# A change to a kernel

A Trainium2 kernel in raw Bass. Each change is traced through the code before it is run; then its result is given, and at the end why.

## The inputs

From the reference program:

~~~python
D_MODEL = 1024
BATCH = 1
SEQ = 256
DEPTH = 2
DEC_BATCH = 8
DEC_SEQ = 8
PAST_LEN = 1024
PAGE_SIZE = 128
BRANCH_W = 512
N_BRANCH = 4
A_HEADS = 4
A_DK = 128
A_DV = 128
B_HEADS = 8
B_Q_RANK = 384
B_KV_RANK = 256
B_NOPE = 64
B_ROPE = 32
B_VDIM = 64
C_CH = 512
C_WIDTH = 31
D_HEADS = 4
D_DK = 128
D_DV = 128
FFN_HIDDEN = -(-8 * D_MODEL // (3 * 256)) * 256
CHUNK = 128
Q_BLOCK = 128
ROPE_BASE = 10000.0
LN_EPS = 1e-5
RMS_EPS = 1e-6
DEEPNORM_ALPHA = (2 * DEPTH) ** 0.25
DEEPNORM_BETA = (8 * DEPTH) ** -0.25
CACHE_W = B_KV_RANK + B_ROPE
IN_SIZES = (A_HEADS * A_DK, A_HEADS * A_DK, A_HEADS * A_DV, A_HEADS * A_DV, A_HEADS, A_HEADS,
            B_Q_RANK, B_KV_RANK, B_ROPE,
            2 * C_CH,
            D_HEADS * D_DK, D_HEADS * D_DK, D_HEADS * D_DV, D_HEADS * D_DV,
            N_BRANCH * D_MODEL)
IN_OFFSETS = tuple(int(o) for o in np.cumsum(IN_SIZES)[:-1])
N_IN = int(sum(IN_SIZES))
A_F_OFFSET = IN_OFFSETS[4]
~~~

The reference program's inputs, by name, type and shape:

~~~text
x_prompt: float32 [1, 256, 1024]
x_sample: float32 [8, 8, 1024]
cache_mla: float32 [2, 80, 128, 288]
state_mlstm_C: float32 [2, 8, 4, 128, 128]
state_mlstm_n: float32 [2, 8, 4, 128]
state_mlstm_m: float32 [2, 8, 4]
state_conv: float32 [2, 8, 30, 512]
state_ret: float32 [2, 8, 4, 128, 128]
page_table: int32 [8, 8]
c_prompt: float32 [1, 1024]
c_sample: float32 [8, 1024]
w_ada: float32 [2, 1024, 6144]
b_ada: float32 [2, 6144]
w_in: float32 [2, 1024, 9896]
b_in: float32 [2, 9896]
mla_q_norm: float32 [2, 384]
mla_w_uq: float32 [2, 384, 768]
mla_kv_norm: float32 [2, 256]
mla_w_uk: float32 [2, 256, 8, 64]
mla_w_uv: float32 [2, 256, 8, 64]
conv_w: float32 [2, 31, 512]
conv_b: float32 [2, 512]
conv_ln_g: float32 [2, 512]
conv_ln_b: float32 [2, 512]
w_branch: float32 [2, 4, 512, 1024]
w_out: float32 [2, 1024, 1024]
ln1_g: float32 [2, 1024]
ln1_b: float32 [2, 1024]
w_ffn1: float32 [2, 1024, 2816]
w_ffn3: float32 [2, 1024, 2816]
w_ffn2: float32 [2, 2816, 1024]
ln2_g: float32 [2, 1024]
ln2_b: float32 [2, 1024]
~~~

## The kernel

This version passes the check below. Parts that the changes do not touch are left out, as marked.

~~~python
from contextlib import ExitStack
import numpy as np
import concourse.bass as bass
from concourse import mybir
from concourse.alu_op_type import AluOpType as ALU
F32 = mybir.dt.float32
F32R = mybir.dt.float32r
I32 = mybir.dt.int32
ACT = mybir.ActivationFunctionType
AX = mybir.AxisListType.X
P = 128
D_MODEL, SEQ, DEPTH, NB, TS, PAST, PAGE = 1024, 256, 2, 8, 8, 1024, 128
NS = NB * TS
T = SEQ + NS
KC = D_MODEL // P
H = 4
BH, NOPE, ROPE, VD = 8, 64, 32, 64
QR, KVR = 384, 256
# ... lines 19 to 24 left out
LN_EPS, RMS_EPS = 1e-5, 1e-6
QSCALE = P ** -0.5
BSCALE = (NOPE + ROPE) ** -0.5
# ... lines 28 to 37 left out
for _n, _w in (("aq", 512), ("ak", 512), ("av", 512), ("ao", 512), ("ai", 4), ("af", 4), ("bq", QR), ("bkv", KVR),
               ("bkr", ROPE), ("ca", CCH), ("cg", CCH), ("dq", 512), ("dk", 512), ("dv", 512), ("dg", 512),
               ("gates", 4 * D_MODEL)):
# ... lines 41 to 51 stand in the diff
    for _h in (0, 4):
        BLOCKS += [("in", f"g{_n}_{_h}", f"g{_n}_{_h + 1}"), ("in", f"g{_n}_{_h + 2}", f"g{_n}_{_h + 3}"), ("branch", _n, _h)]
# ... lines 54 to 61 left out
BLOCKS += [("in", "g1_6", "g1_7")]
BLOCKS += [("branch", 1, 0), ("branch", 1, 4)]
FFN = [("ffn", j) for j in range(FT)] + [("ffn2", i) for i in range(11)]
BLOCKS += [("out", i) for i in range(4)] + FFN[:1] + [("ada", 20)] + FFN[1:2] + [("ada", 23)] + FFN[2:] + STAGED
# ... lines 66 to 76 stand in the diff
        if _more and _b[0] == "ffn2" and _b[1] - 1 in ADA_BEHIND:
            ORDER.append((_l + 1, ("ada", ADA_BEHIND[_b[1] - 1])))
    if _more:
        ORDER += [(_l + 1, ("ada", 8)), (_l + 1, ("in", "small", "kv0")), (_l + 1, ("ada", 9))]
# ... lines 81 to 86 left out
SM = {}
# ... lines 88 to 91 left out
NSM = _at
# ... lines 93 to 101 left out
def constants():
# ... lines 103 to 153 left out
    c["eps"] = np.tile(np.array([[LN_EPS, RMS_EPS, 1.0, 0.0]], f), (P, 1))
# ... lines 155 to 163 left out
class Counts:
    def __init__(self, nc, ctx, known):
        self.nc, self.ctx, self.known = nc, ctx, known
        self.sems, self.value, self.total = {}, {}, {}
        self.waited, self.last = {}, {}
        self.layer = 0
# ... lines 170 to 173 left out
    def ev(self, name, label, by=1, layer=None):
        key = name, self.layer if layer is None else layer, label
        self.total[name] = self.total.get(name, 0) + by
        assert key not in self.value, key
        self.value[key] = self.total[name]
        self.last[name.split("_")[0]] = (name, self.total[name])
        return self.sem(name), by
    def at(self, name, label, layer=None):
        return self.sem(name), self.known[name, self.layer if layer is None else layer, label] if self.known else 1
    def times(self, name, each, layer=None):
        return self.sem(name), each * ((self.layer if layer is None else layer) + 1)
def decoder_program(nc, a, known):
    ctx = ExitStack()
    with ctx:
# ... lines 188 to 193 left out
        C = Counts(nc, ctx, known)
        ev, at, times = C.ev, C.at, C.times
# ... lines 196 to 201 left out
        def cs(name):
            o, n = CAT[name]
            return const[:, o:o + n]
        ident, gather = cs("ident"), cs("gather")
        ones = cs("causal")[:, P:2 * P]
        smallw = sb("smallw", [P, NSM])
# ... lines 208 to 229 left out
        stats = sb("stats", [P, 128])
# ... lines 231 to 253 left out
        grow = part(6 * T, dict(r=6, t=T), "r t", start=hh0)[0:4]
# ... lines 255 to 297 left out
        banks = {}
# ... lines 299 to 302 left out
        def landed(eng, block, layer=None):
# ... lines 304 to 313 left out
        with nc.Block() as block:
            block_end = {}
            @block.tensor
            def _(pe):
                zi, mi, turned = [0], [0], [0] * DEPTH
                zfree, mfree = [None] * 3, [None] * 4
                def bank(kind, name, freed_by, layer=None):
                    layer = C.layer if layer is None else layer
                    i, frees, tiles = (zi, zfree, zps) if kind == "z" else (mi, mfree, mps)
                    n = i[0] % len(tiles)
                    i[0] += 1
                    if frees[n]:
                        pe.wait_ge(*at(*frees[n]))
                    frees[n] = (*freed_by, layer)
                    banks[layer, name] = tiles[n]
                    return tiles[n]
                def weights(want, layer=None):
                    g = landed(pe, want, layer)
                    return g, ring[:, g % RING, :]
                def last_use(g, sem, name, layer=None):
                    block_end[g] = (sem, name, C.layer if layer is None else layer)
                for C.layer in range(DEPTH):
# ... lines 336 to 421 left out
                    def in_tiles(names, free, first=False, fill=(None, None)):
                        q = SPLIT.index(("in",) + names)
                        n, _ = weights(("in",) + names)
                        if first and C.layer:
                            opening_pair(q, n, names, free)
                            last_use(n, "pe_z", names[1])
                            return
                        for j, name in enumerate(names):
                            if first and j == 0:
                                opening_tile(q, n, name, free[j])
                            else:
                                split_tile(q, n, j, name, free[j], uhi, ulo)
                            if j == 1:
                                last_use(n, "pe_z", name)
                            if fill[j]:
                                fill[j]()
                    def turn(p, layer=None):
# ... lines 439 to 445 stand in the diff
                    def condition(i, layer, ks=range(KC)):
                        if ("ada", i) in STAGED:
                            pe.wait_ge(*times("in_staged", 16 * len(STAGED), layer))
                            n, w = None, staged["ada", i]
                        else:
                            n, w = weights(("ada", i), layer)
                        ps = banks[layer, ("ada", i)] if ks.start else bank("m" if layer and i < 8 or i >= 22 else "z", ("ada", i), ("act_mod", i), layer)
                        for k in ks:
                            g = 32 * (k % 4)
                            last = nc.tensor.matmul(ps[g:g + 32, 0:256], siluc[:, k, :], w[:, k * 256:(k + 1) * 256], start=k < 4, stop=k >= 4)
                        if ks.stop < KC:
                            return
                        last.then_inc(*ev("pe_z", ("ada", i), layer=layer))
                        if n is not None:
                            last_use(n, "pe_z", ("ada", i), layer)
                    def ada(a0, a1, through=True, layer=None):
                        layer = C.layer if layer is None else layer
                        for i in range(a0, a1):
                            condition(i, layer)
                            if i % 2 == 0 and turned[layer] < i:
                                turn(i // 2 - 1, layer)
                        if through:
                            turn(a1 // 2 - 1, layer)
# ... lines 469 to 481 left out
                    group("m", "kr_swap", ("dve_b", "kr t2"), [(cs("swapB")[64:96, 64:96], krz[64:96, :])], lambda ps: ps[64:96, 0:T])
                    pe.wait_ge(*at("act_b", ("sq", 1)))
                    group("m", "rms_kv", ("act_b", "std kv"), [(ones, sq5[:, k, :]) for k in range(2)])
                    def rms_bq():
# ... lines 486 to 495 stand in the diff
                    last_use(n, "pe_z", ("uq", 5))
                    pe.wait_ge(*at("dve_b", ("ckv", 1)))
                    ps = bank("m", "ckvT", ("act_q", "ckvtok"))
# ... lines 499 to 508 left out
                    pe.wait_ge(*times("in_wuv", 16))
# ... lines 510 to 521 left out
                    def prompt_scores(h):
                        if h == 0:
                            pe.wait_ge(*at("dve_q", "qpes"))
                            pe.wait_ge(*at("pool_k", "kpe all"))
                            pe.wait_ge(*at("dve_q", ("kodd", 3)))
                        for i in range(2):
                            group("m", ("ps", h, i), ("dve_pa", ("s", h, i)), [(q96[0:96, h, i * P:(i + 1) * P], k96[0:96, h, 0:(i + 1) * P])],
                                  lambda ps: ps[:, 0:(i + 1) * P])
                    def prompt_values(h):
                        for i in range(2):
                            pe.wait_ge(*at("dve_pa", ("norm", h, i)))
                            ps = bank("m", ("ppT", h, i), ("act_pa", ("ppT", h, i)))
                            for k in range(i + 1):
                                last = nc.tensor.transpose(ps[:, k * P:(k + 1) * P], pp[:, i, k * P:(k + 1) * P], ident)
                            last.then_inc(*ev("pe_m", ("ppT", h, i)))
                    def prompt_out(h):
                        if h == 0:
                            pe.wait_ge(*at("act_q", ("vlat", 1)))
                        o = 64 * (h % 2)
                        ps = bank("m", ("po", h), ("act_pa", ("yb", h)))
                        pe.wait_ge(*at("act_pa", ("ppT", h, 1)))
                        s = ppT[:, h % 2, :]
                        nc.tensor.matmul(ps[o:o + 64, 0:SEQ], vlat[:, 0, h * VD:(h + 1) * VD], s[:, 0:SEQ], start=True, stop=False)
                        nc.tensor.matmul(ps[o:o + 64, P:SEQ], vlat[:, 1, h * VD:(h + 1) * VD], s[:, SEQ:SEQ + P], start=False,
# ... lines 546 to 565 stand in the diff
                            if t == 0:
                                pe.wait_ge(*at("dve_dk" if X == "d" and s == "k" else f"act_{X}", (X + s, 3)))
                            ps = bank("m", (X, s + "T", t), (f"act_{X}t" if s == "k" else f"dve_{X}t", (s, t)))
# ... lines 569 to 571 left out
                    def scores(X, h):
                        if h == 0:
                            pe.wait_ge(*at("dve_a" if X == "a" else "dve_dk", (X + "q", 3)))
# ... lines 575 to 781 left out
                        def go():
                            if b >= 1:
                                sample_back(b - 1)
                            if b < NB:
                                sample_turn(b)
                            if b == CONV_NORM:
                                channel_sum("conv var", sqc, 4, ("act_cy", ("sq", 3)), ("act_cy", "std"))
                        return go
                    def at_the_end(b):
                        def go():
                            if b < NB:
                                sample_values(b)
                            else:
                                sample_out()
# ... lines 796 to 812 left out
                        return nc.tensor.matmul(banks[C.layer, ("strips", which)][g:g + 32, 0:T], ones[:, 0:32], u[:, k, :], start=k < 4, stop=k >= 4)
# ... lines 814 to 906 left out
                    def early_sums(j):
# ... lines 908 to 915 left out
                        elif j == 11:
                            pe.wait_ge(*at("act_n", ("strips", 2)))
                            group("m", ("mean", 2), ("dve_r", ("mu", 2, KC - 2)), [(gather, std[:])])
                    def last_sums():
# ... lines 920 to 933 stand in the diff
                            i = d * FT + j
# ... lines 935 to 954 left out
            def _(sp):
# ... lines 956 to 995 left out
                for g, (C.layer, b_) in enumerate(ORDER):
# ... lines 997 to 1012 left out
                    if b_ == ("ffn", 1):
                        sp.wait_ge(*times("out_rows", 32))
                        sp.wait_ge(*times("out_m", 16))
                        sp.wait_ge(*times("out_conv", 32))
                        sp.wait_ge(*times("out_state_ap", 16))
                        sp.wait_ge(*times("out_state_a", 16))
                        sp.wait_ge(*times("out_state_dp", 16))
                        sp.wait_ge(*times("out_state_d", 16))
                    if b_ == ("ffn", 15) and C.layer + 1 < DEPTH:
                        sp.wait_ge(*at("dve_r", ("x", 1, KC - 1)))
                        load_small(C.layer + 1)
# ... lines 1024 to 1030 stand in the diff
                        sp.wait_ge(*at("dve_b", "kpe"))
                        sp.dma_start(of(dram("o_rows_c"), "p c t"), ckv[:]).then_inc(C.sem("out_rows"), 16)
                        sp.dma_start(of(dram("o_rows_k"), "p t"), kpe[64:96, :]).then_inc(C.sem("out_rows"), 16)
                    if BLOCKS[n] == ("in", "cg3", "ca3"):
                        sp.wait_ge(*at("pe_m", ("po", BH - 1)))
                        sp.dma_start(ucs[:, :, :, 0:CW - 1], of(dram("hist"), "p j b t")).then_inc(C.sem("in_hist"), 16)
                    if BLOCKS[n] == ("in", "dq2", "dq3"):
                        sp.wait_ge(*at("act_ac", 1))
                        sp.dma_start(of(dram("o_cn_p"), "p h d"), cnp).then_inc(C.sem("out_state_ap"), 16)
                        sp.wait_ge(*at("dve_g", "mout"))
# ... lines 1041 to 1077 left out
            def _(act):
                for C.layer in range(DEPTH):
                    def go(sem, label, out, in_, func, **kw):
                        in_turn(act, "act")
                        return nc.scalar.activation(out, in_, func, **kw).then_inc(*ev(sem, label))
# ... lines 1083 to 1088 left out
                    def ada(a0, a1, layer=None):
                        layer = C.layer if layer is None else layer
                        for i in range(a0, a1):
                            act.wait_ge(*at("pe_z", ("ada", i), layer))
                            if i >= 2:
                                act.wait_ge(*at("pe_m", ("adaT", i // 2 - 1), layer))
                            elif layer:
                                act.wait_ge(*at("pe_m", ("adaT", 11), layer - 1))
                            in_turn(act, "act")
                            nc.scalar.activation(rowb[:, i % 2, :], banks[layer, ("ada", i)][:, 0:256], ACT.Copy).then_inc(*ev("act_mod", i, layer=layer))
# ... lines 1099 to 1114 left out
                    def after(name, *halves):
                        high(1 + [q for q, b in enumerate(SPLIT) if name in b[1:]][0], halves)
# ... lines 1117 to 1123 left out
                    if C.layer == 0:
                        for first in (0, KC // 2):
                            for n, i in enumerate(ADA_FIRST):
                                if n // 4 == first // 4:
# ... lines 1128 to 1131 left out
                                    nc.scalar.activation(rowb[:, i % 2, :], banks[0, ("ada", i)][:, 0:256], ACT.Copy).then_inc(*ev("act_mod", i))
# ... lines 1133 to 1143 left out
                    else:
                        act.wait_ge(*at("dve_u", "sc"))
                        for k in range(KC):
                            act.wait_ge(*at("dve_r", ("xn", 2, k), C.layer - 1))
                            prompt_high(k)
                            if k % (KC // 2) == KC // 2 - 1:
# ... lines 1150 to 1155 stand in the diff
                    act.wait_ge(pre["pre_const"], 16)
                    after("small", 0)
                    after("kv0", 1)
                    for i, name in enumerate(("kv0", "kv1", "bq0", "bq1", "bq2")):
                        if i >= 1:
                            after(name, (i + 1) % 2)
                        ps = z(name)
                        go("act_b", ("z", i), ckv[:, i, :] if i < 2 else bqz[:, i - 2, :], ps[:, 0:T], ACT.Identity, bias=sw(name))
# ... lines 1164 to 1173 stand in the diff
                        go("act_q", ("qr", r), qr[:, r, :], z(("uq", 4 + r))[:, 0:T], ACT.Copy)
                    go("act_q", "ckvtok", ckvtok[0:NS, :], m("ckvT")[0:NS, 0:KVR], ACT.Copy)
                    for j in range(4):
                        go("act_q", ("keven", j), k96[0:64, 2 * j, :], z(("kn", j))[0:64, 0:SEQ], ACT.Copy)
# ... lines 1178 to 1187 stand in the diff
                            go("act_pa", ("e", h, i), pp[:, i, 0:(i + 1) * P], pp[:, i, 0:(i + 1) * P], ACT.Exp,
                               bias=stats[:, 4 + i:5 + i], scale=BSCALE, accum_out=stats[:, 8 + i:9 + i])
                    def prompt_turned(h):
                        if h >= 2:
                            act.wait_ge(*at("pe_m", ("po", h - 2)))
                        go("act_pa", ("ppT", h, 0), ppT[:, h % 2, 0:P], m(("ppT", h, 0))[:, 0:P], ACT.Copy)
                        go("act_pa", ("ppT", h, 1), ppT[:, h % 2, P:3 * P], m(("ppT", h, 1))[:, 0:2 * P], ACT.Copy)
                    def prompt_y(h):
                        o = 64 * (h % 2)
# ... lines 1197 to 1228 stand in the diff
                        go("act_g", ("exp", t), col4[0:tn, t, 32:100], ps[0:tn, 32:100], ACT.Exp)
                    go("act_g", "wint", wint[:].rearrange("p h t -> p (h t)"), m("wint")[:, 0:H * NS], ACT.Exp)
# ... lines 1231 to 1242 left out
                    def head_norm(X, t):
                        tn = TOK[t][1]
                        act.wait_ge(*at(f"dve_{X}h", ("offset", t)))
                        for h in (2, 3):
                            go(f"act_{X}h", ("n", t, h), hh[0:tn, t, h, :], hh[0:tn, t, h, :], ACT.Identity,
                               bias=stats[0:tn, 32 + 8 * t + 2 * h:33 + 8 * t + 2 * h], scale=stats[0:tn, 64 + 4 * t + h:65 + 4 * t + h])
# ... lines 1249 to 1253 left out
                    def pair_keys(X, p):
                        if p == 0:
                            act.wait_ge(*at(f"pool_{X}k", 2))
                        if p >= 2:
                            act.wait_ge(*at("pe_m", (X, "cs", p - 2 + NB // 2, 1)))
                        elif X == "d":
                            act.wait_ge(*at("pe_m", ("a", "cs", NB - 2 + p, 1)))
                        go(f"act_{X}m", p, kmb[0:NS, p % 2, :], ktok[0:NS, 2].rearrange("p h d -> p (h d)"), ACT.Identity,
                           scale=cs("pairs")[0:NS, p:p + 1])
# ... lines 1263 to 1273 stand in the diff
                    after("dk0", 0)
                    decay(3)
                    after("dk1", 1)
# ... lines 1277 to 1305 left out
                    def gates(n, half, count=4, follow=True):
                        for i in range(half, half + count):
                            if follow:
                                after(f"g{n}_{i}", i % 2)
                            if n == GATE_ORDER[3]:
                                dst = acc[:, i, :]
                            else:
                                k = gate_seq.index((n, i))
                                dst = gt[:, k % 4, :]
                                if k >= 4:
                                    act.wait_ge(*at("dve_br", gate_seq[k - 4]))
                                elif k == 0:
                                    act.wait_ge(*times("out_conv", 32))
                            go("act_gt", (n, i), dst, z(f"g{n}_{i}")[:, 0:T], ACT.Sigmoid, bias=sw(f"g{n}_{i}"))
# ... lines 1320 to 1333 left out
                    gates(3, 1, 1)
# ... lines 1335 to 1341 stand in the diff
                            act.wait_ge(*at("dve_c", ("mu", j)))
# ... lines 1343 to 1345 left out
                    def conv_silu():
                        for j in range(4):
                            act.wait_ge(*at("dve_c", ("xn", j)))
                            go("act_cy", j, y[:, 2, j, :], y[:, 2, j, :], ACT.Silu, bias=sw("clb", j), scale=sw("clg", j))
                    def sample_exp(b):
# ... lines 1351 to 1356 left out
                        go("act_s", ("e", b, 1), pb[0:NS, r, 512:576], pb[0:NS, r, 512:576], ACT.Exp,
                           bias=stats[0:NS, 100 + r:101 + r], scale=BSCALE, accum_out=stats[0:NS, 105 + 2 * r:106 + 2 * r])
# ... lines 1359 to 1454 left out
                    def normed_high(k):
                        act.wait_ge(*at("dve_r", ("xn", 1, k)))
                        nc.scalar.activation(xhi[:, k, 0:SEQ], x[:, k, 0:SEQ], ACT.Identity, bias=mod[:, 24 + k, 0:1],
                                             scale=mod[:, 32 + k, 0:1]).then_inc(*ev("act_x", k))
# ... lines 1459 to 1472 left out
                    for k in range(KC // 2, KC):
                        nc.scalar.activation(acc[:, k, 0:SEQ], x[:, k, 0:SEQ], ACT.Identity, bias=mod[:, 24 + k, 0:1],
                                             scale=mod[:, 32 + k, 0:1]).then_inc(*ev("act_x", ("value", k)))
# ... lines 1476 to 1502 left out
                    go("act_n", ("sq", 2, KC - 1), acc[:, KC - 1, :], u[:, KC - 1, :], ACT.Square)
# ... lines 1504 to 1515 stand in the diff
                            act.wait_ge(*at("dve_r", ("xn", 2, k)))
                            nc.scalar.activation(x[:, k, :], u[:, k, :], ACT.Identity, bias=sw("ln2b", k)).then_inc(*ev("act_n", ("x", 2, k)))
            @block.vector
            def _(dve):
                for C.layer in range(DEPTH):
                    def V():
                        in_turn(dve, "dve")
                        return nc.vector
# ... lines 1524 to 1531 left out
                    def ada(a0, a1, layer=None):
                        layer = C.layer if layer is None else layer
                        dve.wait_ge(*times("in_small", 16, layer))
# ... lines 1535 to 1543 stand in the diff
                            return v[:, :, 1:9].rearrange("p k (b t) -> p k b t", t=1).to_broadcast([P, KC // 2, NB, TS])
                        samples = taps_ps[:, :].rearrange("p (k t) -> p k t", k=KC)
                        for first in (0, KC // 2):
# ... lines 1547 to 1551 left out
                            dve.wait_ge(*at("dve_mod", 2 * p + 5))
# ... lines 1553 to 1608 left out
                    V().tensor_scalar_add(grow[:, 5, :], ps[32:36, 0:T], sw("small")[32:36]).then_inc(*ev("dve_s", "f"))
                    V().tensor_scalar_add(krz[64:96, :], ps[64:96, 0:T], sw("small")[64:96]).then_inc(*ev("dve_s", "kr"))
                    dve.wait_ge(*at("dve_s", "f"))
                    V().scalar_tensor_tensor(out=grow[:, 1, :], in0=grow[:, 5, :], scalar=-1.0, in1=grow[:, 5, :], op0=ALU.mult, op1=ALU.max).then_inc(*ev("dve_g", "abs"))
                    dve.wait_ge(*at("dve_s", "kr"))
                    V().tensor_tensor(kpe[64:96, :], krz[64:96, :], cs("cosB")[64:96, :], ALU.mult).then_inc(*ev("dve_b", "kr t1"))
                    V().tensor_tensor(krz[64:96, :], m("kr_swap")[64:96, 0:T], cs("sinB")[64:96, :], ALU.mult).then_inc(*ev("dve_b", "kr t2"))
# ... lines 1616 to 1624 left out
                    V().reciprocal(tmp[:, 1, :], tmp[:, 0, :]).then_inc(*ev("dve_b", "r bq"))
                    dve.wait_ge(*at("dve_b", "r bq"))
# ... lines 1627 to 1632 stand in the diff
                        V().tensor_copy(q96[0:64, 2 * j + 1, :], ps[64:128, 0:T]).then_inc(*ev("dve_q", ("odd", j)))
                    for j in range(4):
# ... lines 1635 to 1637 left out
                    for r in range(2):
                        dve.wait_ge(*at("act_q", ("qr", r)))
                        ps = m(("qr_swap", r))
                        V().tensor_tensor(tmp[:, 1, :], ps[:, 0:T], cs("sinB"), ALU.mult).then_inc(*ev("dve_q", ("t2", r)))
                        V().tensor_tensor(tmp[:, 0, :], qr[:, r, :], cs("cosB"), ALU.mult).then_inc(*ev("dve_q", ("t1", r)))
# ... lines 1643 to 1646 left out
                    for c in range(2):
                        ps = z(("qa", c))
                        V().tensor_copy(qabs[:, c, :, :].rearrange("p b (h t) -> p h b t", h=BH),
                                      ps[:, :].rearrange("p (h b t) -> p h b t", h=BH, b=NB)).then_inc(*ev("dve_q", ("qabs", c)))
# ... lines 1651 to 1656 left out
                        V().scalar_tensor_tensor(out=lf, in0=g7, scalar=0.0, in1=grow[:, 3, :], op0=ALU.min, op1=ALU.subtract).then_inc(*ev("dve_g", "lf"))
# ... lines 1658 to 1661 left out
                        V().tensor_copy(grow[:, 3, :], lf).then_inc(*ev("dve_g", "lf copy"))
                        V().tensor_copy(grow[:, 4, :], grow[:, 0, :]).then_inc(*ev("dve_g", "i copy"))
                        dve.wait_ge(*at("dve_g", "i copy"))
                        first = grow[:, 3, SEQ:T:TS]
                        V().tensor_tensor(mout[:, 1:9], first, m0[:], ALU.add).then_inc(*ev("dve_g", "lf m0"))
                        dve.wait_ge(*at("dve_g", "lf m0"))
                        V().tensor_tensor(grow[:, 4, SEQ:T:TS], mout[:, 1:9], grow[:, 0, SEQ:T:TS], ALU.max).then_inc(*ev("dve_g", "i first"))
                        V().memset(first, NEG).then_inc(*ev("dve_g", "lf first"))
                        dve.wait_ge(*at("dve_g", "lf first"))
                        V().tensor_tensor_scan(g7, grow[:, 3, :], grow[:, 4, :], 0.0, ALU.add, ALU.max).then_inc(*ev("dve_g", "m"))
                        dve.wait_ge(*at("dve_g", "m"))
                    def decay_rows():
                        V().tensor_copy(mout[:, 0:1], grow[:, 5, SEQ - 1:SEQ]).then_inc(*ev("dve_g", "mout p"))
                        V().tensor_copy(mout[:, 1:9], grow[:, 5, SEQ + TS - 1:T:TS]).then_inc(*ev("dve_g", "mout"))
                        V().tensor_tensor(growk[:, 0:T], grow[:, 2, :], g7, ALU.subtract).then_inc(*ev("dve_g", "b-m"))
# ... lines 1677 to 1679 left out
                    def input_rows():
                        dve.wait_ge(*at("pool_z", "r4"))
                        V().tensor_tensor(grow[:, 3, :], grow[:, 0, :], grow[:, 2, :], ALU.subtract).then_inc(*ev("dve_g", "i-b"))
                        dve.wait_ge(*at("dve_g", "i-b"))
                        V().tensor_copy(r4[0:4, :], grow[:, 3, :]).then_inc(*ev("dve_g", "r4 a"))
                        V().tensor_scalar_mul(r4[64:68, :], g7, -1.0).then_inc(*ev("dve_g", "r4 b"))
                        V().tensor_scalar_add(r4[96:100, 0:SEQ], grow[:, 3, 0:SEQ], growk[:, SEQ - 1:SEQ]).then_inc(*ev("dve_g", "r4 c"))
                        V().tensor_tensor(r4[96:100, SAMP].rearrange("p (b t) -> p b t", b=NB), grow[:, 3, SAMP].rearrange("p (b t) -> p b t", b=NB),
                                        growk[:, SEQ + TS - 1:T:TS].rearrange("p (b t) -> p b t", t=1).to_broadcast([4, NB, TS]),
                                        ALU.add).then_inc(*ev("dve_g", "r4"))
                    def prompt_max(h):
                        for i in range(2):
# ... lines 1692 to 1696 left out
                            V().tensor_tensor(pp[:, i, 0:n], m(("ps", h, i))[:, 0:n], cs("negP")[:, 256 - n:256], ALU.add).then_inc(*ev("dve_pa", ("s", h, i)))
                            dve.wait_ge(*at("dve_pa", ("s", h, i)))
                            V().reduce_max(stats[:, i:i + 1], pp[:, i, 0:n], AX).then_inc(*ev("dve_pa", ("max", h, i)))
                            dve.wait_ge(*at("dve_pa", ("max", h, i)))
                            V().tensor_scalar_mul(stats[:, 4 + i:5 + i], stats[:, i:i + 1], -BSCALE).then_inc(*ev("dve_pa", ("nm", h, i)))
                    def prompt_norm(h):
                        for i in range(2):
                            dve.wait_ge(*at("act_pa", ("e", h, i)))
# ... lines 1705 to 1710 stand in the diff
                            for h in (j, j + 1):
                                V().tensor_scalar(qm[:, h, :], z(f"aq{h}")[:, 0:T], sw(f"aq{h}"), QSCALE, ALU.add, ALU.mult).then_inc(*ev("dve_a", ("aq", h)))
# ... lines 1713 to 1718 left out
                            decay_rows()
# ... lines 1720 to 1727 stand in the diff
                    def conv_in(j):
                        if j == 0:
                            dve.wait_ge(*at("pe_m", ("po", BH - 1)))
# ... lines 1731 to 1736 left out
                    def decay(h):
                        ps = m(("rb", h))
                        if h >= 2:
                            dve.wait_ge(*at("dve_aw", ("w2", h - 2)))
                        for i, (o, n, src, t, rows_) in enumerate(((0, 256, 0, 0, P), (256, 128, P, 1, P), (384, NS, SEQ, 2, NS))):
                            if i == 0:
                                dve.wait_ge(*at("act_g", ("exp", 2)))
# ... lines 1744 to 1763 left out
                        V().tensor_tensor(wb[0:NS, h % 2, 384:448], ps[0:NS, 384:448], ds, ALU.mult).then_inc(*ev(f"dve_{X}w", ("w2", h)))
# ... lines 1765 to 1859 left out
                    def rotate(x_, h):
# ... lines 1861 to 1863 left out
                        ps, bias = z(f"{x_}{h}"), sw(f"{x_}{h}")
# ... lines 1865 to 2036 left out
                        V().tensor_scalar_mul(u[:, d, :], x[:, d, :], ALPHA).then_inc(*ev("dve_r", "ax"))
# ... lines 2038 to 2052 left out
                        nc.vector.tensor_tensor(u[:, d, SAMP], ps[:, SAMP], u[:, d, SAMP], ALU.add).then_inc(*ev("dve_r", ("mu", 2, d)))
# ... lines 2054 to 2068 left out
                            nc.vector.tensor_scalar_mul(x[:, half, :], x[:, half, :], ALPHA).then_inc(*ev("dve_r", ("ax", half.start)))
# ... lines 2070 to 2079 left out
                            nc.vector.tensor_tensor(u[:, d, SAMP], ps[:, SAMP], x[:, d, SAMP], ALU.add).then_inc(*ev("dve_r", ("r", 1, d)))
# ... lines 2081 to 2091 left out
                            nc.vector.tensor_scalar_mul(ps[:, 0:SEQ], ps[:, 0:SEQ], mod[:, g + d, 0:1]).then_inc(*ev("dve_r", ("gp", which, d)))
# ... lines 2093 to 2155 left out
                        V().tensor_tensor(ps[:, 0:T], ps[:, 0:T], std[:], ALU.mult).then_inc(*ev("dve_r", ("fr", name)))
                        nc.vector.tensor_copy(own, ps[:, T:T + 9]).then_inc(*ev("dve_r", ("fb", name)))
# ... lines 2158 to 2162 left out
                            nc.vector.tensor_tensor(x[:, k, :], u[:, k, :], rstd, ALU.mult).then_inc(*ev("dve_r", ("xn", 1, k)))
# ... lines 2164 to 2219 left out
                        nc.vector.tensor_tensor(normed2[:, k, :], u[:, k, :], rstd, ALU.mult).then_inc(*ev("dve_r", ("xn", 2, k), layer=layer))
# ... lines 2221 to 2228 left out
            def _(pool):
                for C.layer in range(DEPTH):
# ... lines 2231 to 2311 left out
                    def conv_taps(first, last):
                        for k in range(first, last):
# ... lines 2314 to 2319 left out
                            if k == 0:
                                bias = smallw[:, SM["cb"]:SM["cb"] + 4].rearrange("p (j b k) -> p j b k", b=1, k=1).to_broadcast([P, 4, NB, TS])
# ... lines 2322 to 2381 left out
def pack(inp):
# ... lines 2383 to 2396 left out
    for l in range(L):
        w_in, b_in = g["w_in"][l], g["b_in"][l]
        uq = g["mla_w_uq"][l].reshape(QR, BH, NOPE + ROPE)
        uq = tiles(np.concatenate([uq[:, :, :NOPE].reshape(QR, -1), uq[:, :, NOPE:].reshape(QR, -1)], 1)).reshape(P, -1)
        uk = g["mla_w_uk"][l]
# ... lines 2402 to 2444 left out
    turned = np.zeros(latT.shape[:3] + (P,), latT.dtype)
# ... lines 2446 to 2481 left out
~~~

## The check

Each version is built for the chip and then run in the instruction-level simulator with its race detector on. The run must end, and the outputs must be finite and agree with the reference within bounds. A version can fail by a data race, a semaphore race, a deadlock, NaN or inf, wrong values, a read of memory that it has not written, or a refusal by the build. The simulator fills memory that was never written with NaN and refuses most reads of bytes that still belong to an earlier tile.

## Change 1, to the kernel above

~~~diff
--- before.py
+++ after.py
@@ -41,11 +41,11 @@
     OFF[_n] = _at
     _at += _w
 GATE_ORDER = (0, 3, 2, 1)
-A_STREAM = [("ak", 0), ("ak", 2), ("aq", 0), ("aq", 2), ("av", 0), ("av", 2), ("ao", 2)]
+A_STREAM = [("ao", 2), ("ak", 0), ("ak", 2), ("aq", 0), ("aq", 2), ("av", 0), ("av", 2)]
 ADA_FIRST = (0, 1, 4, 5, 2, 3, 6, 7)
 BLOCKS = ([("ada", a) for a in ADA_FIRST] + [("in", "small", "kv0"), ("in", "kv1", "bq0"), ("in", "bq1", "bq2")]
-          + [("in", "ao0", "ao1"), ("uq",), ("uk",), ("ukT",)]
-          + [b for k, (x, i) in enumerate(A_STREAM) for b in (("in", f"{x}{i}", f"{x}{i + 1}"), ("ada", 8 + k))]
+          + [("in", "ao0", "ao1"), ("ada", 8), ("uq",), ("uk",), ("ukT",)]
+          + [b for k, (x, i) in enumerate(A_STREAM) for b in [("in", f"{x}{i}", f"{x}{i + 1}")] + [("ada", 8 + k)] * (k > 0)]
           + [("in", "cg0", "ca0"), ("ada", 15)] + [("in", f"cg{j}", f"ca{j}") for j in range(1, 4)]
           + [("in", f"{x}{i}", f"{x}{i + 1}") for x in ("dk", "dq", "dv", "dg") for i in (0, 2)])
 for _n in GATE_ORDER[:2]:
@@ -66,11 +66,16 @@
 NBLK = len(BLOCKS)
 SPLIT = [b for b in BLOCKS if b[0] in ("in", "out")]
 RING = 3
+PROMPT_ADA = [{k: 8 + k for k in range(7)}, {0: 10, 1: 11, 3: 12, 4: 13, 6: 14}]
 ADA_BEHIND = {2 + a: a for a in range(8)}
 ORDER = []
 for _l in range(DEPTH):
     _more = _l < DEPTH - 1
-    for _b in BLOCKS[8:] if _l else BLOCKS:
+    _blocks = BLOCKS[8:] if _l else BLOCKS
+    if _l:
+        _prompt = {("ada", 8 + _k): [("ada", PROMPT_ADA[_l][_k])] if _k in PROMPT_ADA[_l] else [] for _k in range(7)}
+        _blocks = [_c for _b in _blocks for _c in _prompt.get(_b, [_b])]
+    for _b in _blocks:
         if (_l, _b) in ORDER or _b in STAGED:
             continue
         ORDER.append((_l, _b))
@@ -439,7 +444,7 @@
                         layer = C.layer if layer is None else layer
                         turned[layer] = 2 * p + 2
                         pe.wait_ge(*at("act_mod", 2 * p + 1, layer))
-                        ps = bank("m", ("adaT", p), ("dve_mod", ("sum", p)), layer)
+                        ps = bank("m", ("adaT", p), ("dve_mod", 2 * p + 1), layer)
                         for j in range(4):
                             last = nc.tensor.transpose(ps[:, j * P:(j + 1) * P], rowb[:, j // 2, j % 2 * P:(j % 2 + 1) * P], ident)
                         last.then_inc(*ev("pe_m", ("adaT", p), layer=layer))
@@ -486,10 +491,13 @@
                         pe.wait_ge(*at("act_b", ("sq", 4)))
                         group("m", "rms_bq", ("act_b", "std bq"), [(ones, sq5[:, k, :]) for k in range(2, 5)])
                     in_tiles(("ao0", "ao1"), [("act_a", ("ao", 0)), ("act_a", ("ao", 1))], fill=(rms_bq, None))
+                    fill = PROMPT_ADA[C.layer]
+                    ada(fill[0], fill[0] + 1, through=False)
                     n, w = weights(("uq",))
-                    n2, w2 = weights(("uk",))
                     pe.wait_ge(*at("dve_b", ("bq", 2)))
                     for j in range(6):
+                        if j == 5:
+                            n2, w2 = weights(("uk",))
                         src = [(w[:, (3 * j + k) * P:(3 * j + k + 1) * P] if 3 * j + k < 16 else
                                 w2[:, 1024 + (3 * j + k - 16) * P:1024 + (3 * j + k - 15) * P], bqz[:, k, :]) for k in range(3)]
                         group("z", ("uq", j), ("dve_q", ("odd", j)) if j < 4 else ("act_q", ("qr", j - 4)), src)
@@ -546,20 +554,24 @@
                                          stop=True).then_inc(*ev("pe_m", ("po", h)))
                     def conv_tiles(j, *fill):
                         in_tiles((f"cg{j}", f"ca{j}"), [("act_c", ("sg", j)), ("dve_c", ("glu2", j))], fill=fill)
-                    for i in range(BH):
-                        if i < len(A_STREAM):
-                            xx, j = A_STREAM[i]
-                            fr = "dve_a" if xx == "aq" else "act_a"
-                            in_tiles((f"{xx}{j}", f"{xx}{j + 1}"), [(fr, (xx, j)), (fr, (xx, j + 1))])
+                    for i, (xx, j) in enumerate(A_STREAM):
+                        fr = "dve_a" if xx == "aq" else "act_a"
+                        in_tiles((f"{xx}{j}", f"{xx}{j + 1}"), [(fr, (xx, j)), (fr, (xx, j + 1))])
                         prompt_scores(i)
                         if i >= 1:
                             prompt_values(i - 1)
+                        if i and i in fill:
+                            ada(fill[i], fill[i] + 1, through=False)
                         if i >= 2:
                             prompt_out(i - 2)
-                        if (2 if C.layer else 0) <= i < len(A_STREAM):
-                            ada(8 + i, 9 + i, through=False)
-                    conv_tiles(0, lambda: prompt_out(BH - 2), lambda: prompt_values(BH - 1))
+                    def last_scores():
+                        prompt_scores(BH - 1)
+                        prompt_values(BH - 2)
+                    conv_tiles(0, last_scores, None)
                     ada(15, 16, through=False)
+                    prompt_out(BH - 3)
+                    prompt_out(BH - 2)
+                    prompt_values(BH - 1)
                     def to_tokens(X, t):
                         t0, tn = TOK[t]
                         for s, src in (("k", km), ("v", vm)):
@@ -920,14 +932,17 @@
                         pe.wait_ge(*at("act_n", ("sqs", 2)))
                         ps = bank("m", ("var", 2), ("dve_r", ("xn", 2, KC - 1)))
                         nc.tensor.matmul(ps[:, 0:T], gather, std[:], start=True, stop=False)
-                        if C.layer + 1 < DEPTH:
-                            ada(8, 9, through=False, layer=C.layer + 1)
+                        more = C.layer + 1 < DEPTH
                         pe.wait_ge(*at("dve_r", ("mu", 2, KC - 1)))
                         group("m", ("rest", 2), ("dve_r", ("mu all", 2)), [(ones, u[:, KC - 1, :])])
                         pe.wait_ge(*at("act_n", ("sq", 2, KC - 1)))
                         nc.tensor.matmul(ps[:, 0:T], ones, acc[:, KC - 1, :], start=False, stop=True).then_inc(*ev("pe_m", ("var", 2)))
-                        if C.layer + 1 < DEPTH:
-                            ada(9, 10, through=False, layer=C.layer + 1)
+                        if more:
+                            ada(8, 9, through=False, layer=C.layer + 1)
+                            pe.wait_ge(*at("dve_r", ("rs", 2)))
+                            condition(9, C.layer + 1, range(KC // 2))
+                            pe.wait_ge(*at("dve_r", ("xn", 2, KC // 2 - 1)))
+                            condition(9, C.layer + 1, range(KC // 2, KC))
                     for d in range(KC):
                         ps = bank("z", ("fo", d), ("dve_r", ("r" if d < KC - 1 else "mu", 2, d)))
                         for j in range(FT):
@@ -1024,7 +1039,7 @@
                     if n == 3:
                         sp.dma_start(m0[:], of(dram("m0"), "h b")).then_inc(C.sem("in_m0"), 16)
                         sp.dma_start(wuv[:], of(dram("wuv"), "p c f")).then_inc(C.sem("in_wuv"), 16)
-                    if BLOCKS[n] == ("in", "ak0", "ak1"):
+                    if BLOCKS[n] == ("in", "cg1", "ca1"):
                         sp.dma_start(state[:], of(dram("stateA"), "p b h d")).then_inc(C.sem("in_state_a"), 16)
                     if BLOCKS[n] == ("in", "aq0", "aq1"):
                         sp.wait_ge(*at("dve_b", ("ckv", 1)))
@@ -1150,6 +1165,7 @@
                                 first = k - KC // 2 + 1
                                 act.wait_ge(*at("dve_u", ("s2", first)))
                                 go("act_uh", ("samples", first), uhi[:, first:k + 1, SAMP], samples[:, first:k + 1, :], ACT.Copy)
+                        ada(9, 10)
                         for k in range(KC):
                             nc.scalar.activation(x1[:, k, :], normed2[:, k, :], ACT.Identity, bias=sw("ln2b", k), scale=sw("ln2g", k)
                                                  ).then_inc(*ev("act_n", ("x", 2, k), layer=C.layer - 1))
@@ -1164,10 +1180,12 @@
                         go("act_b", ("sq", i), sq5[:, i, :], ps[:, 0:T], ACT.Square, bias=sw(name))
                     go("act_b", "std kv", std[:], m("rms_kv")[:, 0:T], ACT.Sqrt, bias=cs("eps")[:, 1:2], scale=1.0 / KVR)
                     go("act_b", "std bq", tmp[:, 0, :], m("rms_bq")[:, 0:T], ACT.Sqrt, bias=cs("eps")[:, 1:2], scale=1.0 / QR)
+                    if C.layer:
+                        act.wait_ge(*times("out_y", 32, C.layer - 1))
                     for h in (0, 1):
-                        if C.layer and h == 0:
-                            act.wait_ge(*times("out_y", 32, C.layer - 1))
                         go("act_a", ("ao", h), y[:, 0, h, :], z(f"ao{h}")[:, 0:T], ACT.Sigmoid, bias=sw(f"ao{h}"))
+                    fill = PROMPT_ADA[C.layer]
+                    ada(fill[0], fill[0] + 1)
                     for j in range(4):
                         go("act_q", ("even", j), q96[0:64, 2 * j, :], z(("uq", j))[0:64, 0:T], ACT.Copy)
                     for r in range(2):
@@ -1178,10 +1196,11 @@
                     for t in range(2):
                         go("act_q", ("vlat", t), vlat[:, t, :], z(("vt", t))[:, :], ACT.Copy)
                     after("ao0", 0, 1)
-                    act.wait_ge(*at("dve_g", "abs"))
-                    go("act_g", "e", grow[:, 2, :], grow[:, 1, :], ACT.Exp, scale=-1.0)
-                    act.wait_ge(*at("act_g", "e"))
-                    go("act_g", "ln", grow[:, 3, :], grow[:, 2, :], ACT.Ln, bias=cs("eps")[0:4, 2:3])
+                    def forget_logs():
+                        act.wait_ge(*at("dve_g", "abs"))
+                        go("act_g", "e", grow[:, 2, :], grow[:, 1, :], ACT.Exp, scale=-1.0)
+                        act.wait_ge(*at("act_g", "e"))
+                        go("act_g", "ln", grow[:, 3, :], grow[:, 2, :], ACT.Ln, bias=cs("eps")[0:4, 2:3])
                     def prompt_exp(h):
                         for i in range(2):
                             act.wait_ge(*at("dve_pa", ("nm", h, i)))
@@ -1197,32 +1216,38 @@
                         go("act_pa", ("yb", h), y[o:o + 64, 1, h // 2, 0:SEQ], m(("po", h))[o:o + 64, 0:SEQ], ACT.Copy)
                     act.wait_ge(*at("pe_z", ("uq", 5)))
                     act.wait_ge(*at("dve_q", ("t1", 1)))
-                    for i in range(BH):
-                        xx, j = A_STREAM[i] if i < len(A_STREAM) else ("", 0)
-                        for h in (j, j + 1) if xx else ():
+                    for i in range(len(A_STREAM)):
+                        xx, j = A_STREAM[i]
+                        for h in (j, j + 1):
                             after(f"{xx}{h}", h % 2)
                             if xx == "ak" or xx == "av":
                                 dst = (km if xx == "ak" else vm)[:, h, :]
                                 go("act_a", (xx, h), dst, z(f"{xx}{h}")[:, 0:T], ACT.Identity, bias=sw(f"{xx}{h}"))
                             elif xx == "ao":
                                 go("act_a", (xx, h), y[:, 0, h, :], z(f"{xx}{h}")[:, 0:T], ACT.Sigmoid, bias=sw(f"{xx}{h}"))
+                        if i == 0:
+                            forget_logs()
+                        else:
+                            prompt_turned(i - 1)
                         prompt_exp(i)
-                        if i >= 1:
-                            prompt_turned(i - 1)
+                        if i and i in fill:
+                            ada(fill[i], fill[i] + 1)
                         if i >= 2:
                             prompt_y(i - 2)
-                        if (2 if C.layer else 0) <= i < len(A_STREAM):
-                            ada(8 + i, 9 + i)
                     def conv_sigmoid(j):
-                        after(f"cg{j}", 0)
                         go("act_c", ("sg", j), gt[:, j, :], z(f"cg{j}")[:, 0:T], ACT.Sigmoid, bias=sw(f"cg{j}"))
+                    after("cg0", 0)
+                    prompt_turned(BH - 2)
+                    prompt_exp(BH - 1)
                     conv_sigmoid(0)
+                    after("ca0", 1)
+                    ada(15, 16)
+                    prompt_y(BH - 3)
                     prompt_y(BH - 2)
-                    after("ca0", 1)
                     prompt_turned(BH - 1)
-                    ada(15, 16)
+                    prompt_y(BH - 1)
+                    after("cg1", 0)
                     conv_sigmoid(1)
-                    prompt_y(BH - 1)
                     for t, (t0, tn) in enumerate(TOK):
                         ps = m(("g4T", t))
                         go("act_g", ("col", t), col4[0:tn, t, 0:32], ps[0:tn, 0:32], ACT.Copy)
@@ -1263,11 +1288,13 @@
                     after("ca1", 1)
                     tokens("a", 0)
                     tokens("a", 1)
+                    after("cg2", 0)
                     conv_sigmoid(2)
                     tokens("a", 2)
                     decay(0)
                     after("ca2", 1)
                     decay(1)
+                    after("cg3", 0)
                     conv_sigmoid(3)
                     decay(2)
                     after("ca3", 1)
@@ -1335,7 +1362,11 @@
                     head_norm("d", 1)
                     head_norm("d", 2)
                     gates(3, 2, 2)
-                    gates(3, 4)
+                    gates(3, 4, 2)
+                    gates(3, 6, 2, follow=False)
+                    go("act_s", "early", stats[:, 31:32], ones[:, 0:1], ACT.Exp)
+                    after("g3_6", 0)
+                    after("g3_7", 1)
                     def conv_squares():
                         act.wait_ge(*times("out_conv", 32))
                         for j in range(4):
@@ -1504,12 +1535,10 @@
                     ps = m(("rest", 2))
                     go("act_n", "rest", gt[:, 0, :], ps[:, 0:T], ACT.Copy, scale=-1.0 / D_MODEL)
                     go("act_n", "rest squared", gt[:, 1, :], ps[:, 0:T], ACT.Square, scale=1.0 / D_MODEL)
-                    if C.layer + 1 < DEPTH:
-                        ada(8, 9, C.layer + 1)
                     act.wait_ge(*at("dve_r", ("var", 2)))
                     go("act_n", ("std", 2), std[:], tmp[:, 1, :], ACT.Sqrt, bias=cs("eps")[:, 0:1])
                     if C.layer + 1 < DEPTH:
-                        ada(9, 10, C.layer + 1)
+                        ada(8, 9, C.layer + 1)
                     if C.layer == DEPTH - 1:
                         act.wait_ge(*times("in_ln2", 16))
                         for k in range(KC):
@@ -1535,9 +1564,10 @@
                         for p in range(a0 // 2, a1 // 2):
                             to = mod[:, 4 * p:4 * p + 4, :]
                             dve.wait_ge(*at("pe_m", ("adaT", p), layer))
-                            strips = banks[layer, ("adaT", p)][:, :].rearrange("p (j g c) -> p j c g", j=4, g=4)[:, :, 0:9, :]
-                            V().reduce_sum(to, strips, AX).then_inc(*ev("dve_mod", ("sum", p), layer=layer))
-                            V().tensor_tensor(to, to, smallw[:, 4 * p:4 * p + 4].rearrange("p (j c) -> p j c", c=1).to_broadcast([P, 4, 9]),
+                            turned = banks[layer, ("adaT", p)][:, :].rearrange("p (j g c) -> p j g c", j=4, g=4)
+                            total = turned[:, :, 0, 16:25]
+                            V().reduce_sum(total, turned[:, :, :, 0:9].rearrange("p j g c -> p j c g"), AX).then_inc(*ev("dve_mod", ("sum", p), layer=layer))
+                            V().tensor_tensor(to, total, smallw[:, 4 * p:4 * p + 4].rearrange("p (j c) -> p j c", c=1).to_broadcast([P, 4, 9]),
                                             ALU.add).then_inc(*ev("dve_mod", 2 * p + 1, layer=layer))
                     def modulate_halves():
                         def per_batch(v):
@@ -1627,6 +1657,8 @@
                     for c in range(3):
                         V().scalar_tensor_tensor(out=bqz[:, c, :], in0=bqz[:, c, :], scalar=sw("qn", c), in1=tmp[:, 1, :], op0=ALU.mult,
                                                op1=ALU.mult).then_inc(*ev("dve_b", ("bq", c)))
+                    if PROMPT_ADA[C.layer][0] > 8:
+                        ada(8, 10)
                     for j in range(4):
                         ps = z(("uq", j))
                         dve.wait_ge(*at("act_q", ("even", j)))
@@ -1705,6 +1737,7 @@
                             V().reciprocal(stats[:, 12 + i:13 + i], stats[:, 8 + i:9 + i]).then_inc(*ev("dve_pa", ("r", h, i)))
                             dve.wait_ge(*at("dve_pa", ("r", h, i)))
                             V().tensor_scalar_mul(pp[:, i, 0:(i + 1) * P], pp[:, i, 0:(i + 1) * P], stats[:, 12 + i:13 + i]).then_inc(*ev("dve_pa", ("norm", h, i)))
+                    fill = PROMPT_ADA[C.layer]
                     for i in range(BH):
                         xx, j = A_STREAM[i] if i < len(A_STREAM) else ("", 0)
                         if xx == "aq":
@@ -1720,8 +1753,8 @@
                         elif i == 4:
                             input_rows()
                         prompt_norm(i)
-                        if i in (2, 4, 6):
-                            ada(6 + i, 8 + i)
+                        if i and i in fill and fill[i] % 2 == 0:
+                            ada(fill[i] - 2, fill[i])
                     def tokens(X, t):
                         tn = TOK[t][1]
                         V().tensor_copy(vtok[0:tn, t, :, 0:P], m((X, "vT", t))[0:tn, :].rearrange("p (h d) -> p h d", h=H)).then_inc(*ev(f"dve_{X}t", ("v", t)))
~~~

### Trace

1. Hunks in order.
- `A_STREAM` begins with ("ao", 2). ("ada", 8) moves ahead of ("uq",), and `[("ada", 8 + k)] * (k > 0)` gives ada 9 to 14.
- `PROMPT_ADA` is added, and layer 1's ORDER is remapped through `_prompt`.
- `turn` now frees its m bank by ("dve_mod", 2p+1).
- PE runs `ada(fill[0])` before uq, and uk is awaited only at j == 5.
- PE's prompt loop has 7 trips, with `last_scores` and the tail inside and after `conv_tiles(0, ...)`.
- `last_sums` moves ada 8 and splits `condition(9)`.
- The SP load of stateA moves to cg1.
- ACT gets ada(9) in layer 1's opening, ada(fill[0]), a later `forget_logs`, turned before exp, separate `after` calls, the "early" Exp into stats col 31, and ada(8) after std.
- DVE puts the ada sum into PSUM, and its ada calls follow `fill`.

2. Load order against use. In layer 0, SP order is ao0, ada8, uq, uk, ukT, ao2, ak0, ada9, ak2, ada10, ..., av2, ada14, cg0, ada15. PE uses ao0, ada(8), uq, uk, then i=0: ao2; i=1: ak0, ada(9); i=6: av2, ada(14). These match.
In layer 1, `_prompt` maps ada8 to 10, 9 to 11, 10 to nothing, 11 to 12, 12 to 13, 13 to nothing and 14 to 14. The order becomes ao0, ada10, uq..., ao2, ak0, ada11, ak2, aq0, ada12, aq2, ada13, av0, av2, ada14. PE's fill {0:10, 1:11, 3:12, 4:13, 6:14} takes them at the same places. Ada 8 and 9 of layer 1 are appended at the end of layer 0, so none is missing or doubled.

3. Late uk. Does any uq tile need w2 before j == 5? The test is `3 * j + k < 16`. At j=4 the largest value is 14. At j=5 it is 15, 16, 17, and w2 is bound first. Closed.

4. The sum in PSUM. One adaT bank has 512 columns, as j(4) by g(4) by c(32). The reduce reads c 0:9 of every g and writes c 16:25 of g=0, so the ranges are disjoint. fp32 is a legal 4-byte PSUM write. The tensor_tensor has one PSUM tensor (`total`) and one SBUF tensor (`smallw`), which respects the Trainium skill's PSUM page limit of one PSUM tensor input to a VectorE instruction. Its second step needs the first complete: both go through `V()`, whose `in_turn` body is left out, but the old pair depended the same way through `to`. Could PE overwrite `total` early? The bank is now freed by 2p+1, the increment of the reading tensor_tensor, so it cannot.

5. DVE coverage. Layer 0: fill[2]=10 gives ada(8,10), fill[4]=12 gives (10,12), fill[6]=14 gives (12,14). Layer 1: `ada(8, 10)` runs after bq, fill[3]=12 gives (10,12) and fill[6]=14 gives (12,14). Every p from 4 to 6 is summed once. In layer 1 the first waits for adaT 4. PE issues that turn inside ada(10), before its wait on ("bq", 2), and it needs act_mod 9, which ACT issues in the opening. No cycle.

6. Is there a cycle over the four m banks? Trip 2, layer 0: ps20, ps21, ppT10, ppT11, adaT4 (slot of ps20), po0 (slot of ps21). Trip 3: ps30 and ps31 take the ppT1 slots, freed by ACT's `prompt_turned(1)` in trip 2. ppT20 takes adaT4's, freed by DVE's ada after norm(2), and `prompt_values(2)` needs norm(2) anyway. ppT21 takes po0's, freed by `prompt_y(0)` in trip 2.
Tail: ps70 and ps71 take ppT50/51; ppT60 takes adaT6 (DVE trip 6); ppT61 takes po4 (y(4), trip 6). po5 and po6 take ps70/71, and ppT70/71 take ppT60/61, freed by `prompt_turned(6)`. ACT does turned(6), exp(7), sigmoid, ada(15), y(5), y(6), turned(7), which waits on po5. PE issues po5 and po6 before values(7). No cycle.

7. Turned before exp: `prompt_turned(i-1)` needs PE's values(i-1), which follows scores(i) and needs norm(i-1), thus exp(i-1) of the previous trip. ppT slot reuse still waits on po(h-2). Closed.

8. z banks. Each full trip takes two tiles and one ada, three slots. Across uq: ao0, ao1, ada, uq0 (freed by ao0), uq1 (ao1), uq2 (act_mod). ACT issues ao0, ao1, ada(fill[0]), then the evens, in that order. Closed.

9. Layer end. PE: var, rest, ada 8, then a wait on ("rs", 2), half of condition 9, a wait on ("xn", 2, 3), and the rest. ACT: std, then ada(8), needing pe_z 8 and adaT 3, both before the rs wait. The rs event follows std, and xn carries layer 0's key through `layer=layer`. The second half takes `banks[layer, ("ada", 9)]` because ks.start is 4, with start=False on that open group. The third z slot after ada 9 (kv1) waits on act_mod 9, which ACT issues before it needs kv1. The definition of "rs" is left out; nothing printed contradicts it.

10. forget_logs. It needs only ("dve_g", "abs"), issued early, and precedes prompt_exp(0), so a DVE wait on "ln" cannot hold up exp. Its order with lf is by DVE's own waits, left out.

11. `after` calls. Old `conv_sigmoid(j)` held after(cg j, 0). Now cg0, cg1, cg2 and cg3 each appear once before their sigmoid, and ca0 to ca3 keep theirs. Gates 3_6 and 3_7 run with follow=False, and their two `after` calls follow. Gate (3,7) waits on dve_br (3,3), fed by branch(3,0), earlier in order. No half is lost.

12. "early": stats column 31, from the constant ones, so finite. Printed users are 0 to 15, 32 and up, 64 and up, 100 and up; none names 31. The remaining stats users are left out.

13. stateA load moved later: readers count in_state_a with an unchanged name, and the later issue leaves earlier users of the bytes more room. SP's waits before cg1 were not added to. The readers themselves are left out.

14. Weighing. No certain fault follows. The riskiest new access is `total` written into the adaT bank; the free event ("dve_mod", 2p+1) and the disjoint columns close it. The residue is in unseen lines: stats col 31, ("rs", 2), and the stateA neighbours. The forecast is a pass.

Verdict before the run: it passes the check (chance of passing: 77 in 100).

### Result

The version passed the check. It also gave the right result on a Trainium2 chip.

## Why change 1 passed

A near version deadlocked:

~~~text
DeadlockException: Deadlock detected!
simulate(): machine quiescent with 13 timeline(s) still parked — deadlock:
  Core 0: PE waits for DVE, DVE waits for PE.
  Core 0: PE is stuck at I-6302 (Matmult, kernel.py:345): dve_mod (Sem122) is 32 and must be >= 34. DVE I-20437 (TensorReduce, kernel.py:1569) would add 1, but comes 75 instructions after I-20317, where DVE is stuck; 15 more instructions would add to it.
  Core 0: DVE is stuck at I-20317 (EventSemaphore, just before kernel.py:1727): pe_m (Sem111) is 211 and must be >= 212. PE I-6302 (Matmult, kernel.py:345) would add 1, but PE is stuck at it; 188 more instructions would add to it.
[cut]
~~~

From that version to this one:

~~~diff
--- before.py
+++ after.py
@@ -1658,4 +1658,6 @@
                         V().scalar_tensor_tensor(out=bqz[:, c, :], in0=bqz[:, c, :], scalar=sw("qn", c), in1=tmp[:, 1, :], op0=ALU.mult,
                                                op1=ALU.mult).then_inc(*ev("dve_b", ("bq", c)))
+                    if PROMPT_ADA[C.layer][0] > 8:
+                        ada(8, 10)
                     for j in range(4):
                         ps = z(("uq", j))
@@ -1736,4 +1738,5 @@
                             dve.wait_ge(*at("dve_pa", ("r", h, i)))
                             V().tensor_scalar_mul(pp[:, i, 0:(i + 1) * P], pp[:, i, 0:(i + 1) * P], stats[:, 12 + i:13 + i]).then_inc(*ev("dve_pa", ("norm", h, i)))
+                    fill = PROMPT_ADA[C.layer]
                     for i in range(BH):
                         xx, j = A_STREAM[i] if i < len(A_STREAM) else ("", 0)
@@ -1751,6 +1754,6 @@
                             input_rows()
                         prompt_norm(i)
-                        if i in (2, 4, 6):
-                            ada(6 + i, 8 + i)
+                        if i and i in fill and fill[i] % 2 == 0:
+                            ada(fill[i] - 2, fill[i])
                     def tokens(X, t):
                         tn = TOK[t][1]
~~~

The riskiest place is layer 1's `adaT` 4 bank. There `PROMPT_ADA` starts with `{0: 10`, so PE's `ada(fill[0], fill[0] + 1, through=False)` runs `turn(4)` before `uq`, taking one of four m banks. `turn` frees it by `("dve_mod", 2 * p + 1)`, here 9.

The near version kept `if i in (2, 4, 6): ada(6 + i, 8 + i)`, so DVE summed pair 4 only at the end of trip 2. Its message fits the count. Layer 0 gives 12 pairs of two increments, 24; layer 1's pairs 0 to 3 give 8 more, 32. PE waited for 34, pair 4's second increment. I-6302 is also the instruction that would give DVE its 212. DVE is stuck 75 instructions before the `reduce_sum`, likely at the scores add in `prompt_max`. The pair is likely `("ps", 0, 0)`, the fourth m bank after `adaT` 4 if the left-out lines take none beyond `qr_swap` 0 and 1 and `ckvT`.

The line that keeps it right is `if PROMPT_ADA[C.layer][0] > 8: ada(8, 10)`, placed before the prompt loop. The later condition `fill[i] % 2 == 0` then gives (10, 12) at trip 3 and (12, 14) at trip 6. The rule comes from the code: a bank's freeing event must not sit behind work that needs the bank.

The trace in hindsight. Step 5 decided it: it found DVE's early `ada(8, 10)` in layer 1 and traced its wait on `adaT` 4 back to `act_mod` 9. It did not ask who next takes `adaT` 4's bank, which is the wait in the near version's message. Step 6 ran the four m banks by hand only in layer 0, where `fill` starts with 8 and pair 4 is turned in trip 2.

Steps 4, 9, 10, 11, 12 and 13 rested partly on left-out lines: `in_turn`, the `rs` event and opening order, the waits before `lf`, `gate_seq`, other users of stats column 31, and the readers of `state`. The pass settles these for the simulator; the chip run gave the right result too.

To carry over. When a layer's fill schedule moves a transpose earlier in a rotating set of banks, check for each layer that the event freeing its bank is issued before the consumer's queue waits on the next tile in that bank.
